# A change to a kernel

A Trainium2 kernel in Tile. Each change is traced through the code before it is run; then its result is given, and at the end why.

## The inputs

From the reference program:

~~~python
D_MODEL = 1024
BATCH = 1
SEQ = 1024
DEPTH = 2
GRID_W = 64
CTX_LEN = 256
HEAD_DIM = 64
FOURIER_GROUPS = 4
FOURIER_GROUP_CH = 64
FOURIER_W = FOURIER_GROUPS * FOURIER_GROUP_CH
G_HEADS = 8
G_KV = 2
G_GROUP = G_HEADS // G_KV
W_HEADS = 4
W_KV = 2
W_GROUP = W_HEADS // W_KV
WINDOW = 128
Q_BLOCK = 128
N_BRANCH = 3
SPLIT_SIZES = (FOURIER_W,
               G_HEADS * HEAD_DIM, G_KV * HEAD_DIM, G_KV * HEAD_DIM,
               W_HEADS * HEAD_DIM, W_KV * HEAD_DIM, W_KV * HEAD_DIM,
               N_BRANCH * D_MODEL)
IN_W = sum(SPLIT_SIZES)
ROPE_THETA = 10000.0
N_EXPERTS = 16
CAPACITY_FACTOR = 2
EXPERT_FF = D_MODEL
EPS = 1e-6
NEG_INF = -1e30
kernel_name = "hybrid_dit_fourier_gqa_window_ecmoe"
_drawn_inputs = setup_inputs
def setup_inputs(seed: int = 0) -> dict:
    key = jax.random.key(seed)
    ks = jax.random.split(key, 24)
    D, F, E = D_MODEL, EXPERT_FF, N_EXPERTS
    nrm = jax.random.normal
    f32 = jnp.float32
    return {
        "x": nrm(ks[0], (BATCH, SEQ, D), f32),
        "c": nrm(ks[1], (BATCH, D), f32),
        "ctx": nrm(ks[2], (BATCH, CTX_LEN, D), f32),
        "c_ctx": nrm(ks[3], (D,), f32),
        "w_ada": nrm(ks[4], (DEPTH, D, 6 * D), f32) * (0.5 * D ** -0.5),
        "b_ada": nrm(ks[5], (DEPTH, 6 * D), f32) * 0.01,
        "norm1_g": 1.0 + 0.05 * nrm(ks[6], (DEPTH, D), f32),
        "w_in": nrm(ks[7], (DEPTH, D, IN_W), f32) * D ** -0.5,
        "q_norm_g": 1.0 + 0.05 * nrm(ks[8], (DEPTH, HEAD_DIM), f32),
        "k_norm_g": 1.0 + 0.05 * nrm(ks[9], (DEPTH, HEAD_DIM), f32),
        "sink": 0.5 * nrm(ks[10], (DEPTH, W_HEADS), f32),
        "w_br_fourier": nrm(ks[11], (DEPTH, FOURIER_W, D), f32) * FOURIER_W ** -0.5,
        "w_br_global": nrm(ks[12], (DEPTH, G_HEADS * HEAD_DIM, D), f32) * (G_HEADS * HEAD_DIM) ** -0.5,
        "w_br_window": nrm(ks[13], (DEPTH, W_HEADS * HEAD_DIM, D), f32) * (W_HEADS * HEAD_DIM) ** -0.5,
        "w_out": nrm(ks[14], (DEPTH, D, D), f32) * D ** -0.5,
        "norm2_g": 1.0 + 0.05 * nrm(ks[15], (DEPTH, D), f32),
        "w_router": nrm(ks[16], (DEPTH, D, E), f32) * D ** -0.5,
        "w_gate_e": nrm(ks[17], (DEPTH, E, D, F), f32) * D ** -0.5,
        "w_up_e": nrm(ks[18], (DEPTH, E, D, F), f32) * D ** -0.5,
        "w_down_e": nrm(ks[19], (DEPTH, E, F, D), f32) * F ** -0.5,
        "final_g": 1.0 + 0.05 * nrm(ks[20], (D,), f32),
    }
def setup_inputs(seed=0):
    import zlib
    import numpy as np
    out = dict(_drawn_inputs(seed))
    spreads = {}
    factors = {'ctx': 3.194,
     'b_ada': 5.48,
     'norm1_g': 4.922,
     'q_norm_g': 8.0,
     'k_norm_g': 8.0,
     'sink': 8.0,
     'norm2_g': 3.54}
    for name, (base, spread) in spreads.items():
        noise = np.random.default_rng([zlib.crc32(name.encode()), seed]).standard_normal(out[name].shape)
        drawn = base * np.exp(spread * noise) if base else spread * noise
        out[name] = __import__('jax').numpy.asarray(drawn.astype(out[name].dtype))
    for name, factor in factors.items():
        out[name] = (out[name] * factor).astype(out[name].dtype)
    return out
~~~

## The kernel

This version passes the check below. Parts that the changes do not touch are left out, as marked.

~~~python
import itertools
import math
from contextlib import ExitStack
import numpy as np
import concourse.bass as bass
import concourse.tile as tile
from concourse import mybir
from concourse._compat import with_exitstack
F32 = mybir.dt.float32
F32R = mybir.dt.float32r
BF16 = mybir.dt.bfloat16
I32 = mybir.dt.int32
U32 = mybir.dt.uint32
AF = mybir.ActivationFunctionType
OP = mybir.AluOpType
# ... lines 16 to 18 left out
D = 1024
SEQ = 1024
CTX = 256
NE = 16
# ... lines 23 to 35 left out
C_SEL = 7296
# ... lines 37 to 41 left out
    hi = r(a)
    lo = r(a - hi)
# ... lines 44 to 82 left out
    for k0 in range(5):
# ... lines 84 to 89 left out
    for k0 in range(2):
# ... lines 91 to 96 left out
def f(ap):
    return ap.bitcast(F32)
# ... lines 99 to 101 left out
def hybrid_kernel(ctx, tc, x, c, ctxt, c_ctx, w_ada, b_ada, norm1_g, w_in, q_norm_g, k_norm_g,
# ... lines 103 to 105 left out
    V, S, G, PE, SP = nc.vector, nc.scalar, nc.gpsimd, nc.tensor, nc.sync
    if dbg is not None:
        V, S, G, PE, SP = (dbg.wrap(e) for e in (V, S, G, PE, SP))
    mark = dbg.mark if dbg is not None else (lambda *a: None)
    lab = dbg.lab if dbg is not None else (lambda *a: None)
# ... lines 111 to 113 left out
    misc = ctx.enter_context(tc.tile_pool(name="misc", bufs=1))
# ... lines 115 to 118 left out
    dp = ctx.enter_context(tc.tile_pool(name="dp", bufs=1, space=DRAM))
# ... lines 120 to 125 left out
            banks[name] = (bstack.enter_context(tc.tile_pool(name="ps" + name, bufs=bufs, space=PSUM)), n)
    def acc(name):
        pool, n = banks[name]
        return pool.tile([128, n], F32, name="acc" + name)
    def cut_main():
        cut(A=(2, 1024), T=(2, 512), C=(1, 512), O=(1, 512))
    def cut_attn():
        cut(S=(3, 512), T=(2, 512), O=(2, 512), X=(1, 512))
    placed = {}
    def reg(o, n, dt=F32):
        assert 0 <= o and o + n <= ASZ, (o, n)
        if (o, n, dt) not in placed:
            nm = f"a{o}_{n}_{'r' if dt == F32R else 'f'}"
            placed[o, n, dt] = nc.alloc_sbuf_tensor_at(nm, [128, n], dt, offset=slab + 4 * o).ap()
        return placed[o, n, dt]
    def regr(o, n):
        return reg(o, n, F32R)
    xd = dp.tile([SEQ, D], F32, name="xd")
    xcd = dp.tile([CTX, D], F32, name="xcd")
    hd = dp.tile([SEQ, D], F32, name="hd")
    hcd = dp.tile([CTX, D], F32, name="hcd")
# ... lines 147 to 152 left out
    ident = misc.tile([128, 128], F32, name="ident")
# ... lines 154 to 165 left out
    sinkb = misc.tile([128, 4], F32, name="sinkb")
# ... lines 167 to 172 left out
    aff48 = misc.tile([48, 512], F32, name="aff48")
    idxl = misc.tile([128, NE], I32, name="idxl")
    afl = misc.tile([128, NE], F32, name="afl")
    idxc = misc.tile([128, 4], I32, name="idxc")
    afc = misc.tile([32, NE], F32, name="afc")
    class Ring:
# ... lines 179 to 184 stand in the diff
            hi = regr(oh, kk * n).rearrange("p (k n) -> p k n", k=kk)
            raw = reg(ol, kk * n).rearrange("p (k n) -> p k n", k=kk)
            lo = regr(ol, kk * n).rearrange("p (k n) -> p k n", k=kk)
# ... lines 188 to 201 stand in the diff
        return ap.rearrange("(k p) n -> p k n", p=128)
    def mm3(*a):
        mm3_(PE, *a)
    def mm3_(PE, ps, lh, ll, rh, rl, start, stop):
        PE.matmul(ps, lhsT=lh, rhs=rh, start=start, stop=False)
        PE.matmul(ps, lhsT=lh, rhs=rl, start=False, stop=False)
# ... lines 208 to 213 stand in the diff
        return acc("T")
    def rsq(v, n, mean):
        V.tensor_scalar(v, v, mean, EPS, op0=OP.mult, op1=OP.add)
# ... lines 217 to 221 left out
        for _ in range(3):
# ... lines 223 to 234 left out
        pt = accT()
# ... lines 236 to 246 left out
    def ada(units, kk, raws, prods, accs, V=V, G=G, act=False):
# ... lines 248 to 252 left out
        def load():
            i = loaded[0]
            loaded[0] += 1
            if i < len(pieces):
                l, b, _, h = pieces[i]
                SP.dma_start(place(raws[i % len(raws)]),
                             kview(w_ada[l, 128 * kk * h:128 * kk * (h + 1), 512 * b:512 * b + 512]))
        def total(l, b, n, acc_):
            ps = accC()[0:n]
            for t, a in enumerate(acc_):
                hi, lo = t512(128, 512, F32R), t512(128, 512, F32R)
# ... lines 264 to 269 left out
        for _ in range(len(raws) - 1):
# ... lines 271 to 299 left out
        for _, d in due:
            total(*d)
    units1 = [(1, b, 2) for b in range(4)] + [(1, b, 1) for b in range(4, 12)]
    def ada_row(l, b, src, row, bg=None, n=2):
# ... lines 304 to 325 left out
    def ada_first(l, o):
# ... lines 327 to 341 left out
        for b in (0, 3, 1, 2):
            ps = accA()[0:34, 0:512]
            for k in range(8):
                if b < 3:
                    PE.matmul(ps[0:2], lhsT=c2[:, k], rhs=w[b, k // 4][:, k % 4], start=k == 0, stop=k == 7)
                else:
                    hi, lo = w[b, k // 4][k % 4 // 2]
# ... lines 349 to 363 left out
    def norm1(xt):
        nt = len(xt)
# ... lines 366 to 376 left out
    def modulate(xt, t, dst_hi, dst_lo, toff):
        nt = len(xt)
        for k in range(8):
# ... lines 380 to 386 left out
            hs = dst_hi[:, k, toff:toff + n]
# ... lines 388 to 390 left out
    def rope(ps, nh, C, Sn, dst, gain=None):
# ... lines 392 to 407 left out
    def head_rstd(ps, nh):
# ... lines 409 to 412 left out
        V.tensor_reduce(s, jk[:, :n].rearrange("p (h d) -> p h d", h=nh), axis=AX.X, op=OP.add)
        return rsq(s, nh, 1.0 / HD)
    wp = pairs([2048 * i for i in range(6)], 1024)
# ... lines 416 to 422 stand in the diff
    def layer_tables(l):
        SP.dma_start(gqk[:, 0], q_norm_g[l:l + 1, :].to_broadcast([128, 64]))
        SP.dma_start(gqk[:, 1], k_norm_g[l:l + 1, :].to_broadcast([128, 64]))
        SP.dma_start(sinkb, sink[l:l + 1, :].to_broadcast([128, 4]))
    def qtile(ps, blk, tile_i, isctx, kvonly):
        q = CQ if isctx else Q
        j = tile_i
        kj = j if isctx else j + 2
        if blk == 0:
            S.copy((FCB if isctx else FB)[:, j], ps[:, 0:256])
        if blk in (0, 1) and not kvonly:
# ... lines 434 to 449 left out
        if blk in (1, 2):
# ... lines 451 to 462 left out
            elif isctx:
                S.copy(dst, kp)
            else:
                rope(kp, 2, cs[:, j, 0], cs[:, j, 1], dst)
# ... lines 467 to 473 stand in the diff
            c0 = 512 * blk + (256 if kvonly else 0)
            n = 256 if kvonly else 512
            u = [wp.load(kview(w_in[l, 256 * i:256 * i + 256, c0:c0 + n]), 2, n) for i in range(4)]
            for j in range(nt):
# ... lines 478 to 488 stand in the diff
                    for _ in range(fills[0][2]):
                        next(fills[0][1], None)
                if j == 4 and blk == 2 and not isctx:
                    pre2()
            if blk == 1 and not isctx:
                pre2 = fourier_pre()
    def dft_pair(PE, po, YH, YL, yr, yi, cc, th, tl_, cr, ci):
        mm3_(PE, po, YH[:, yr, cc], YL[:, yr, cc], th[:, cr], tl_[:, cr], True, yi is None)
        if yi is not None:
            mm3_(PE, po, YH[:, yi, cc], YL[:, yi, cc], th[:, ci], tl_[:, ci], False, True)
    def dft_chan(PE, S, pf, bh, bl, XH, XL, a0, a1, sgn, ov, sc):
        pv = pf[:, :128 * (a1 - a0)].rearrange("p (a b) -> p a b", b=128)
# ... lines 501 to 504 left out
        S.activation(ov, pv, AF.Copy, scale=sc)
    def fourier_ctx(o):
        th, tl_ = regr(o, 512), regr(o + 512, 512)
        G.dma_start(th, consts[:, C_TCH:C_TCH + 512])
        G.dma_start(tl_, consts[:, C_TCL:C_TCL + 512])
        bh, bl = regr(o + 1024, 384), regr(o + 1408, 384)
        G.dma_start(bh, consts[:, C_BDH:C_BDH + 384])
        G.dma_start(bl, consts[:, C_BDL:C_BDL + 384])
        Y = reg(o + 1792, 512).rearrange("p (a n) -> p a n", a=2)
        YL = regr(o + 1792, 512).rearrange("p (a n) -> p a n", a=2)
        YH = regr(o + 2304, 512).rearrange("p (a n) -> p a n", a=2)
        XH = regr(o + 2816, 512).rearrange("p (a n) -> p a n", a=2)
        XL = regr(o + 3328, 512).rearrange("p (a n) -> p a n", a=2)
        FT = reg(o + 3840, 256)
        V.tensor_add(Y[:, 0], FCB[:, 0], FCB[:, 1])
        V.tensor_sub(Y[:, 1], FCB[:, 0], FCB[:, 1])
        S.copy(YH, Y)
        V.tensor_sub(YL, Y, f(YH))
        yield
# ... lines 524 to 530 stand in the diff
            yield
            dft_chan(PE, S, accT(), bh, bl, XH, XL, 0, 2, 1, FT.rearrange("p (b a) -> p a b", a=2), 1.0 / 128)
            SP.dma_start(odc[128 * ct:128 * ct + 128, :], FT)
            yield
    FYH = regr(0, 2048).rearrange("p (a n) -> p a n", a=8)
    FYL = regr(2048, 2048).rearrange("p (a n) -> p a n", a=8)
    def fourier_pre():
        AB = reg(0, 2048).rearrange("p (a n) -> p a n", a=8)
# ... lines 539 to 560 left out
    def fourier_lat(V, S, G, PE, bank):
# ... lines 562 to 567 left out
        def load(i):
            if i < len(jobs_):
                k0 = jobs_[i][1]
                th, tl_ = tabs[i] = regr(4096 + 768 * (i % 3), 384), regr(4480 + 768 * (i % 3), 384)
                G.dma_start(th, consts[:, C_TLH + 384 * k0:C_TLH + 384 * k0 + 384])
                G.dma_start(tl_, consts[:, C_TLL + 384 * k0:C_TLL + 384 * k0 + 384])
# ... lines 574 to 579 left out
        for i, (ct, k0) in enumerate(jobs_):
            cc = slice(128 * ct, 128 * ct + 128)
            yr, yi = ylist[k0]
            po = bank()[:, 0:256]
# ... lines 584 to 588 left out
            yield
            if k0 == 4:
                fv = FT.rearrange("p (b a) -> p a b", a=8)
                fm = fv[:, 7:4:-1, ::-1]
                for a0, a1, sgn, ov in ((0, 3, 1, fv[:, 0:3]), (3, 5, 1, fv[:, 3:5]), (1, 4, 2, fm)):
                    lab('four2', ct, a0)
                    dft_chan(PE, S, bank(), bh, bl, XH, XL, a0, a1, sgn, ov, 1.0 / 256)
                    if a0 != 1:
# ... lines 597 to 642 stand in the diff
        o = offs[cnt[name] % len(offs)]
        cnt[name] += 1
        return reg(o, n, dt)
    class Pin:
        def __init__(self, eng):
            self.eng = eng
# ... lines 649 to 656 stand in the diff
        last = -1
        for i in range(1, len(gs)):
            end = gs[i]["s0"] - 1
            early = gs[i - NQ]["s1"] + 1 if i >= NQ else 0
            b0 = min(max(early, int(n) - 2, last + 1), max(end - 2, early, last + 1))
            p3 = min(b0 + 1, max(end - 1, b0))
            n = max(n, p3 + 1)
            left = sum(w[i])
            lim = max(end - 4 + 1, p3 + 1)
            rt = max(rate, left / max(lim - n, 0.5))
            at = []
            for x in w[i]:
                at.append(min(int(n), max(end - 1, p3)))
                n += x / rt
            last = p3
            plan.append((b0, p3, at))
# ... lines 673 to 693 stand in the diff
            (b0, nb) = band
            g = dict(ty=ty, kv=kv, q=q, band=band, sink=sink_, masks=masks, dst=dst, row=row, col=col,
                     keys=[0, 1] + [2 + b0 + i for i in range(nb)])
            gs.append(g)
        if need_ctx:
# ... lines 699 to 708 left out
        for kv in range(2):
            if need_ctx:
                for j in range(2):
                    add(0, (kv,) * 4, CQ[:, j, 256 * kv:256 * kv + 256], (0, 0), False, {}, odc, 256 + 256 * kv, 128 * j)
# ... lines 713 to 731 stand in the diff
            g["m"] = st.tile([128, 4, 3], F32, name="m", bufs=4)
            g["us"] = units(g)
# ... lines 734 to 744 stand in the diff
            for h in range(4):
                us += [(h, 256 + 128 * b0 + 512 * i, min(512, 128 * nb - 512 * i)) for i in range((nb + 3) // 4)]
                us.append((h, 0, 256))
            return us
        def smax(g, u):
            lab('smax', g['i'], u)
# ... lines 751 to 757 stand in the diff
            pend[(ns[0] - 1) % 3] = g["a", u] = (a, lambda: rmax(g, u))
        def rmax(g, u):
            if ("a", u) not in g:
                return
            a, _ = g.pop(("a", u))
            lab('rmax', g['i'], u)
            h, k0, n = g["us"][u]
            V.tensor_reduce(g["m"][:, h, u % g["nu"]:u % g["nu"] + 1], a[:, :n], axis=AX.X, op=OP.max)
        def mdiag(g):
            lab('mdiag', g['i'])
            m = g["m"]
            for i in range(1, g["nu"]):
                V.tensor_max(m[:, :, 0], m[:, :, 0], m[:, :, i])
            if g["sink"]:
                V.tensor_max(m[:, :, 0], m[:, :, 0], sink8)
            g["mr"] = mrs[:, g["i"] % 6]
            V.tensor_copy(g["mr"], m[:, :, 0])
        def mrow(g):
            lab('mrow', g['i'])
            b = sbank()
            for h in range(4):
                PE.transpose(b[0:1, 128 * h:128 * h + 128], f(g["mr"])[:, h:h + 1], ident)
            S.copy(g["qm"][64:65], b[0:1])
        def scores(g, t):
            lab('scores', g['i'], t)
# ... lines 783 to 796 stand in the diff
                          rhs=maskb[:, 1 - mk][:, None, :].to_broadcast([128, 4, 128]),
                          start=False, stop=True, skip_group_check=True)
            p = ring("p", 512)
            S.activation(p, s, AF.Exp, scale=sc)
            g["p", t] = p
        def pv(g, t):
            lab('pv', g['i'], t)
            O, p = OB[g["i"] % 2], g.pop(("p", t))
            last = t == len(g["keys"]) - 1
            for h0, h1 in spans(g):
                c = slice(128 * h0, 128 * h1)
                PE.matmul(O[0:65, c], lhsT=VT[:, g["keys"][t], 2 * g["ty"] + g["kv"][h0], 0:65], rhs=p[:, c],
                          start=t == 0 and h0 == 0, stop=last, skip_group_check=True)
# ... lines 810 to 815 left out
        def outp(g):
            lab('outp', g['i'])
            u, O = ring("u", 512), OB[g["i"] % 2]
            S.copy(u[0:65], O[0:65])
            if g["sink"]:
                V.tensor_add(u[64:65], u[64:65], g["es"][64:65])
            d, c = g["dst"], slice(g["col"], g["col"] + 128)
            j, h0 = g["col"] // 128 + (8 if d is odc else 0), (g["row"] - 256) // 64
            g["rd"] = st.tile([16, 32], F32, name="rd", bufs=4)
            g["rdd"], row = [x[j, h0:h0 + 4].rearrange("h q -> (h q)") for x in (rdd, sdd)]
# ... lines 826 to 829 left out
        def recip(g):
            lab('recip', g['i'])
# ... lines 832 to 840 stand in the diff
        steps = [(g, t) for g in gs for t in range(len(g["keys"]))]
        acts = [[] for _ in range(len(steps) + 12)]
        n0 = 0
        for g in gs:
            g["s0"] = n0
            n0 += len(g["keys"])
            g["s1"] = n0 - 1
# ... lines 848 to 884 stand in the diff
                acts[min(b0 + 0, p3)].append(lambda g=g: prep2(g))
                acts[p3].append(lambda g=g: prep3(g))
                for u, n in enumerate(at):
                    acts[n].append(lambda g=g, u=u: smax(g, u))
                    first[n + 1].append(lambda g=g, u=u: rmax(g, u))
                md = min(at[-1] + 1, g["s0"] - 1)
                acts[md].append(lambda g=g: mdiag(g))
                acts[min(md + 1, g["s0"] - 1)].append(lambda g=g: mrow(g))
            if g["sink"]:
# ... lines 894 to 911 stand in the diff
        t = 1 if isctx else 0
# ... lines 913 to 927 stand in the diff
        def loads():
            def part(k0, k1):
                SP.dma_start(OR[:, k0:k1], odx[128 * k0:128 * k1, c0:c0 + N].rearrange("(k p) n -> p k n", p=128))
            part(0, 2)
            raw, hi, lo = reg(RW + 512, 512), regr(RW, 512), regr(RW + 512, 512)
            for p in (0, 32):
                SP.dma_start(raw[p:p + 6, :N].rearrange("p (j q) -> p j q", q=128),
# ... lines 935 to 938 left out
            for k in range(8):
# ... lines 940 to 942 left out
                if k >= 2:
                    rb = accT()[:, :N]
                    p, q = 32 * (k // 5), 128 * ((k - 2) % 3)
                    for h in (hi, lo):
                        PE.matmul(rb, lhsT=sel[p:p + 6, q:q + 128], rhs=h[p:p + 6, :N], start=h is hi, stop=h is lo)
                    V.tensor_mul(a, a, rb)
                S.copy(OH[:, k], a)
                V.tensor_sub(OL[:, k], a, f(OH[:, k]))
                yield
        def rows_in():
            SP.dma_start(g1b, modd[l][t:t + 1, 2048:3072].to_broadcast([128, 1024]))
# ... lines 954 to 968 stand in the diff
                    def gate(dt, k):
                        mm3(pss[dt][:, 0:N], wh[:, k, dd[dt]], wl[:, k, dd[dt]], HH[:, k], HL[:, k], k == 0, k == 7)
# ... lines 971 to 974 left out
                    for dt in range(2):
                        gp, bp = pss[dt][:, 0:N], pss[dt][:, 512:512 + N]
# ... lines 977 to 994 left out
        def out_proj(nxt):
            un = [wm.load(kview(w_out[l, :, 256 * db:256 * db + 256]), 8, 256) for db in range(2)]
            if nxt:
                nxt[0]()
                ld = nxt[1]()
            for db in range(4):
                dd = slice(256 * db, 256 * db + 256)
                wh, wl = un[db] if db < 2 else wm.load(kview(w_out[l, :, dd]), 8, 256)
# ... lines 1003 to 1015 left out
        def tail():
# ... lines 1017 to 1050 left out
        def soften(lg, i0, i1):
# ... lines 1052 to 1062 left out
            for i in range(n):
                PE.transpose(pt[0:NE, 128 * i:128 * i + 128], af[:, i], ident)
            V.tensor_copy(affdst[:, 128 * i0:128 * i1], pt[0:NE, :128 * n])
        def finish(wlast):
            late_ = [wlast.load(kview(w_out[l, :, 256 * db:256 * db + 256]), 8, 256) for db in (2, 3)] if isctx else None
# ... lines 1068 to 1074 stand in the diff
            def out(i, db):
                dd = slice(256 * db, 256 * db + 256)
                wh, wl = un[db]
                ps = accA()[:, 0:256]
                for k in range(8):
                    mm3(ps, MH[:, k, 128 * i:128 * i + 128], ML[:, k, 128 * i:128 * i + 128], wh[:, k], wl[:, k],
                        k == 0, k == 7)
                yt = t512(128, 512)[:, 0:256]
                V.tensor_mul(yt, ps, g1b[:, dd])
                V.tensor_add(xs[i][:, dd], xs[i][:, dd], yt)
            def p1(i):
                norm2((i,), s2, hs)
            def p2(i):
                route(i, lg, hs)
            def p3(i):
                soften(lg, i, i + 1)
            plan = ("02 03 00 01 p10 10 11 p20 12 13 p11 p30 p21 p31" if isctx else
                    "00 10 01 11 02 03 p10 12 13 p11 p20 20 21 p21 p30 22 23 p12 30 p31 31 p22 32 33 p13 p32 p23 p33")
            for z in plan.split():
                if z[0] == "p":
# ... lines 1095 to 1101 stand in the diff
            s = slice(8 * q, 8 * q + 8)
            V.max(out=v[:, s], in_=a)
            V.max_index(out=vi[:, s], in_max=v[:, s], in_values=a)
            if q < cap // 8 - 1:
                V.match_replace(out=a, in_to_replace=v[:, s], in_values=a, imm_value=-1.0)
            yield
# ... lines 1108 to 1121 left out
        pt = accT()
# ... lines 1123 to 1127 left out
    affc = misc.tile([NE, 256], F32, name="affc")
# ... lines 1129 to 1131 left out
        for _ in topk(affc, NE, 32, topc, PV):
            pass
        v, vf = topc[:, 0:32], topc[:, 64:96]
        pt = accT()
# ... lines 1136 to 1141 left out
    def gather(dst, src, idx, G=G):
        G.indirect_dma_start(out=dst, out_offset=None, in_=src,
                             in_offset=bass.IndirectOffsetOnAxis(ap=idx, axis=0))
    def scatter_add(dst, src, idx):
        G.indirect_dma_start(out=dst, out_offset=bass.IndirectOffsetOnAxis(ap=idx, axis=0),
                             in_=src, in_offset=None, compute_op=OP.add)
    def moe_lat(l):
# ... lines 1149 to 1153 left out
        raw = [reg(b + 1024, 1024)] * 2
# ... lines 1155 to 1160 left out
        def first(e):
# ... lines 1162 to 1164 left out
        for e in range(NE):
            i2 = e % 2
            gather(raw[i2], hd, idxl[:, e:e + 1])
            for q in range(2):
# ... lines 1169 to 1171 left out
                pv = pt.rearrange("p (k n) -> p k n", k=4)
# ... lines 1173 to 1208 left out
        t0 = 0
# ... lines 1210 to 1227 left out
        S.activation(jk, xsel, AF.Square, accum_out=ss)
        y = rsq(ss, 1, 1.0 / D)
        V.scalar_tensor_tensor(xsel, xsel, y, gf, op0=OP.mult, op1=OP.mult)
        G.indirect_dma_start(out=out[0], out_offset=bass.IndirectOffsetOnAxis(ap=idxl[:, NE - 1:NE], axis=0),
                             in_=xsel, in_offset=None)
# ... lines 1233 to 1238 left out
        raw = [reg(b + 2048 + 1024 * i, 1024) for i in range(2)]
# ... lines 1240 to 1242 left out
        X = [regr(b + 7168 + 2560 * i, 2560).rearrange("p (k n) -> p k n", k=8) for i in range(2)]
        ST = [regr(b + 12288, 2560).rearrange("p (k n) -> p k n", k=8)] * 2
        ada_o = [b + 14848 + 512 * i for i in range(5)]
        fill = ada(units1[6:], 1, ada_o[0:2], ada_o[2:3], ada_o[3:5],
                   Pin(V), Pin(G))
# ... lines 1248 to 1330 left out
        for _ in fill:
# ... lines 1332 to 1351 left out
    for l in range(2):
        need_ctx = l == 0
        xsrc = x[0] if l == 0 else xd
        csrc = ctxt[0] if l == 0 else xcd
# ... lines 1356 to 1371 left out
        for _ in norm1(ct):
# ... lines 1373 to 1376 left out
        for _ in modulate(ct, 1, CH, CL, 0):
# ... lines 1378 to 1380 left out
        def tokens_a():
            mark('n1', l)
            yield from na
            yield from modulate(xa, 0, LH, LL, 0)
            spill(0, LH, LL, 0, 512)
            xb.extend(rows(xsrc[768:1024, :], xo[0:2], G))
        def tokens_b():
            yield from norm1(xb)
# ... lines 1389 to 1394 stand in the diff
        for _ in ta:
# ... lines 1396 to 1404 stand in the diff
        fills = [iter(())] * 3
# ... lines 1406 to 1431 stand in the diff
            for n in range(3):
                at(n, lambda p=prev: steps(p, 1))
            at(3, lambda p=prev: steps(p, 99))
            fill = fills[i]
            for n in range(0 if i == 0 else 3, 10):
                at(n, lambda f_=fill, k=4 if i < 2 else 2: steps(f_, k))
            if i == len(chunks) - 1:
# ... lines 1439 to 1441 left out
            gates(hooks)
            if i + 1 < len(chunks):
                out_proj(chunks[i + 1])
                mark('tail', l, i)
                prev = tail()
            else:
                for _ in top:
                    pass
# ... lines 1450 to 1457 stand in the diff
            moe_both(l)
        else:
            for _ in topk(aff48[32:48], NE, 128, top48[32:48]):
                pass
# ... lines 1462 to 1464 left out
_INS = ['x', 'c', 'ctx', 'c_ctx', 'w_ada', 'b_ada', 'norm1_g', 'w_in', 'q_norm_g', 'k_norm_g', 'sink',
# ... lines 1466 to 1468 left out
def kernel(**inputs):
# ... lines 1470 to 1476 left out
    for name in _INS + ['consts']:
        a = make_consts() if name == 'consts' else _np.ascontiguousarray(inputs[name])
        arrays[f"in_{name}_dram"] = a
        args.append(nc.dram_tensor(f"in_{name}_dram", a.shape, _mybir.dt.from_np(a.dtype), kind="ExternalInput").ap())
    for i, (shape, dtype) in enumerate(_OUTS):
        dt = _mybir.dt.from_np(_np.dtype(dtype))
        args.append(nc.dram_tensor(f"out_{i}_dram", shape, dt, kind="ExternalOutput").ap())
# ... lines 1484 to 1488 left out
~~~

## The check

Each version is built for the chip and then run in the instruction-level simulator with its race detector on. The run must end, and the outputs must be finite and agree with the reference within bounds. A version can fail by a data race, a semaphore race, a deadlock, NaN or inf, wrong values, a read of memory that it has not written, or a refusal by the build. The simulator fills memory that was never written with NaN and refuses most reads of bytes that still belong to an earlier tile. Tile gives a tile its slot at its first write; tiles of one tag take their slots in the order in which the code first writes them, while other ready work may be reordered; a deadlock over slots is found when the kernel is built. The race detector takes semaphore waits and drains, with what follows from them, as order. Queue order serves between TensorE's matmuls and transposes, except in the row-tile case below; on another engine it does not order a compute instruction's write after an earlier compute instruction's read, whatever the distance. It also counts as data races, when nothing orders them, two engines on one PSUM bank and 32-partition quadrant, reads included; two matmuls from different row tiles of one tiling mode into one bank and quadrant; and two Pool instructions in which different Q7 cores both read or both write the same 16 partitions, the cores being counted from each operand's start partition. A wait on an engine's compute instruction covers its earlier compute instructions. Most reads of SBUF or PSUM bytes last written under another tensor's name are refused, padding included.

## Change 1, to the kernel above

~~~diff
--- before.py
+++ after.py
@@ -179,6 +179,11 @@
         def __init__(self, hi, lo, n):
             self.hi, self.lo, self.n, self.i = list(hi), list(lo), n, 0
         def load(self, src, kk, n, pool=0):
+            hi, lo, split = self.begin(src, kk, n, pool)
+            for _ in split:
+                pass
+            return hi, lo
+        def begin(self, src, kk, n, pool=0, V=V, S=S, G=G):
             assert kk * n <= self.n
             oh, ol = self.hi[self.i % len(self.hi)], self.lo[self.i % len(self.lo)]
             self.i += 1
@@ -188,14 +193,16 @@
             for dst, s in (src if isinstance(src, list) else [(slice(0, kk), src)]):
                 SP.dma_start(raw[:, dst], s)
             step = max(1, 1024 // n)
-            for k in range(0, kk, step):
-                c = slice(k, min(k + step, kk))
-                S.copy(hi[:, c], raw[:, c])
-                if k // step < pool:
-                    G.tensor_tensor(lo[:, c], raw[:, c], f(hi[:, c]), op=OP.subtract)
-                else:
-                    V.tensor_sub(lo[:, c], raw[:, c], f(hi[:, c]))
-            return hi, lo
+            def split():
+                for k in range(0, kk, step):
+                    c = slice(k, min(k + step, kk))
+                    S.copy(hi[:, c], raw[:, c])
+                    if k // step < pool:
+                        G.tensor_tensor(lo[:, c], raw[:, c], f(hi[:, c]), op=OP.subtract)
+                    else:
+                        V.tensor_sub(lo[:, c], raw[:, c], f(hi[:, c]))
+                    yield
+            return hi, lo, split()
     def pairs(offs, n):
         return Ring(offs, [o + n for o in offs], n)
     def kview(ap):
@@ -208,6 +215,8 @@
         PE.matmul(ps, lhsT=ll, rhs=rh, start=False, stop=stop)
     def accA():
         return acc("A")
+    def accP():
+        return acc("O")
     def accC():
         return acc("C")
     def accT():
@@ -416,7 +425,7 @@
     O_Q, O_V, O_K, O_F, O_FC, O_CQ, O_H = 12288, 18432, 23552, 26112, 28160, 28672, 30208
     Q = reg(O_Q, 6144).rearrange("p (j n) -> p j n", j=8)
     CQ = reg(O_CQ, 1536).rearrange("p (j n) -> p j n", j=2)
-    VT = reg(O_V, 5120).rearrange("p (j h n) -> p j h n", j=10, h=4)
+    VT = reg(O_V, 2640).rearrange("p (j h n) -> p j h n", j=10, h=4)
     KZ = reg(O_K, 2560).rearrange("p (j n) -> p j n", j=10)
     FB = reg(O_F, 2048).rearrange("p (j n) -> p j n", j=8)
     FCB = reg(O_FC, 512).rearrange("p (j n) -> p j n", j=2)
@@ -467,7 +476,7 @@
             h0 = 2 * (blk - 1)
             vv = vp.rearrange("p (h d) -> p h d", h=2)
             S.copy(VT[:, kj, h0:h0 + 2, 0:64], vv)
-    def project(l, hh, hl, nt, isctx, kvonly, fills=()):
+    def project(l, hh, hl, nt, isctx, kvonly, fills=(), front=None):
         fills = list(fills)
         done = 0
         for blk in ((1, 2) if kvonly else (0, 1, 2)):
@@ -478,11 +487,13 @@
                 while fills and fills[0][0] <= done:
                     for _ in fills.pop(0)[1]:
                         pass
-                ps = accA()
+                ps = accP()
                 for k in range(8):
                     wh, wl = u[k // 2]
                     mm3(ps[:, 512 - n:512], hh[:, k, 128 * j:128 * j + 128], hl[:, k, 128 * j:128 * j + 128],
                         wh[:, k % 2], wl[:, k % 2], k == 0, k == 7)
+                    if front and blk == 2 and j >= 4:
+                        next(front, None)
                 qtile(ps[:, 0:512], blk, j, isctx, kvonly)
                 done += 1
                 if fills:
@@ -524,7 +535,7 @@
         for ct in range(2):
             cc = slice(128 * ct, 128 * ct + 128)
             for k0 in range(2):
-                po = acc("C" if k0 else "O")[:, 0:256]
+                po = acc("S")[:, 0:256]
                 dft_pair(PE, po, YH, YL, k0, None, cc, th, tl_, slice(256 * k0, 256 * k0 + 256), None)
                 S.copy(XH[:, k0], po)
                 V.tensor_sub(XL[:, k0], po, f(XH[:, k0]))
@@ -597,46 +608,62 @@
                         yield
                 SP.dma_start(od[128 * ct:128 * ct + 128, :], FT)
                 yield
-    KS = [O_H + 2560 * i for i in range(4)]
+    O_VF, O_L = O_V + 2640, O_H + 8192
     KT = {}
     def k2fill(n):
         return consts[0:64, None, C_K2:C_K2 + 128].to_broadcast([64, n, 128])
-    def build_k(ty, slots, V, S, G, PE, banks_):
-        hl = [(regr(o, 1280), regr(o + 1280, 1280)) for o in slots]
+    def places(parts):
+        ps = [(k0, n, regr(o, n)) for k0, n, o in parts]
+        def at(k, n):
+            for k0, m, ap in ps:
+                if k0 <= k and k + n <= k0 + m:
+                    return ap[:, k - k0:k - k0 + n]
+            raise AssertionError((k, n))
+        at.parts = ps
+        return at
+    for kv in range(2):
+        KT[0, kv] = [places([(0, 256, O_VF + 512 * kv + 256 * i)] +
+                            [(256 + 512 * m, 512, O_H + 1024 * (4 * kv + 2 * i + m)) for m in range(2)]) for i in range(2)]
+        KT[1, kv] = [places([(0, 1280, O_L + 1280 * (2 * kv + i))]) for i in range(2)]
+    def build_k(ty, V, S, G, PE, bank):
         for kv in range(2):
-            KT[ty, kv] = hl[kv]
-            G.dma_start(hl[kv][1][64:128].rearrange("p (a n) -> p a n", n=128), k2fill(10))
-        parts = [(pt, t0, t1) for pt, (t0, t1) in zip(banks_, ((0, 4), (4, 8), (8, 10)))]
-        for pt, t0, t1 in parts:
+            for _, n, ap in KT[ty, kv][1].parts:
+                G.dma_start(ap[64:128].rearrange("p (a n) -> p a n", n=128), k2fill(n // 128))
+        todo = []
+        for t0, t1 in ((2, 6), (6, 10), (0, 2)):
+            n, d = 128 * (t1 - t0), 128 * t0
+            box = []
+            def split(n=n, d=d, box=box):
+                if not box:
+                    return
+                pt = box.pop()
+                lab('bk', ty)
+                for kv in range(2):
+                    hi, a = KT[ty, kv][0](d, n), slice(64 * kv, 64 * kv + 64)
+                    S.copy(hi[0:64], pt[a, :n])
+                    if ty == 0:
+                        V.tensor_copy(hi[64:128], pt[a, :n])
+                    else:
+                        S.copy(hi[64:128], pt[a, :n])
+                for kv in range(2):
+                    a = slice(64 * kv, 64 * kv + 64)
+                    V.tensor_sub(KT[ty, kv][1](d, n)[0:64], pt[a, :n], f(KT[ty, kv][0](d, n)[a]))
+            pt = bank(split)
+            box.append(pt)
             lab('bk', ty)
             for t in range(t0, t1):
                 PE.transpose(pt[:, 128 * (t - t0):128 * (t - t0) + 128], KZ[:, t, 128 * ty:128 * ty + 128], ident)
+            todo.append(split)
+            yield
+            if len(todo) > 1:
+                todo[-2]()
+                yield
+        todo[-1]()
         yield
-        for kv in range(2):
-            hi, lo = hl[kv]
-            a = slice(64 * kv, 64 * kv + 64)
-            for pt, t0, t1 in parts:
-                lab('bk', ty)
-                n, d = 128 * (t1 - t0), slice(128 * t0, 128 * t1)
-                S.copy(hi[0:64, d], pt[a, :n])
-                if ty == 0:
-                    V.tensor_copy(hi[64:128, d], pt[a, :n])
-                else:
-                    S.copy(hi[64:128, d], pt[a, :n])
-            yield
-        for kv in range(2):
-            hi, lo = hl[kv]
-            a = slice(64 * kv, 64 * kv + 64)
-            for pt, t0, t1 in parts:
-                lab('bk', ty)
-                n, d = 128 * (t1 - t0), slice(128 * t0, 128 * t1)
-                V.tensor_sub(lo[0:64, d], pt[a, :n], f(hi[a, d]))
-            yield
-    A_O = O_H + 10240
-    RINGS = {"p": [A_O, A_O + 512, A_O + 5120, A_O + 5632] + [10752 + 512 * i for i in range(3)],
-             "es": [O_K, O_K + 512, A_O + 1024], "u": [O_K + 1536, O_K + 2048],
-             "qs": [O_F, O_F + 512, O_F + 1024, A_O + 4096],
-             "qm": [O_F + 1536, O_FC, A_O + 4608, O_K + 1024]}
+    RINGS = {"p": [O_H + 512 + 1024 * i for i in range(7)],
+             "es": [O_L + 5120 + 512 * i for i in range(3)], "u": [O_K + 1536, O_K + 2048],
+             "qs": [O_VF + 1024, O_F, O_F + 512, O_F + 1024],
+             "qm": [O_VF + 1536, O_F + 1536, O_FC, O_K + 1024]}
     cnt = {k: 0 for k in RINGS}
     def ring(name, n, dt=F32):
         offs = RINGS[name]
@@ -649,8 +676,8 @@
         def __getattr__(self, name):
             fn = getattr(self.eng, name)
             return lambda *a, **k: tc.keep_in_program_order(fn(*a, **k))
-    def attention(l, need_ctx):
-        attend(need_ctx, *(Pin(e) for e in (V, S, G, PE)))
+    def attention(need_ctx):
+        return attend(need_ctx, *(Pin(e) for e in (V, S, G, PE)))
     def pace(gs, w):
         plan, n, have = [None], 0.0, 0.0
         rate = 1.05 * sum(map(sum, w[1:])) / gs[-1]["s0"]
@@ -673,21 +700,13 @@
         return plan
     NQ = len(RINGS["qs"])
     def attend(need_ctx, V, S, G, PE):
-        cut_attn()
         def qmfill(o):
             G.dma_start(regr(o, 512)[64:128].rearrange("p (a n) -> p a n", n=128), k2fill(4))
-        for o in RINGS["qm"][0:3]:
-            qmfill(o)
-        X = acc("X")
-        SB = [acc("S") for _ in range(3)]
+        X, SB, ST, OB = [], [], [], []
         ns = [0]
-        ST = [acc("T") for _ in range(2)]
-        OB = [acc("O") for _ in range(2)]
         sc = HD ** -0.5
         sink8 = st.tile([128, 4], F32, name="sink8")
         junk = st.tile([128, 1], F32, name="junk")
-        V.tensor_scalar_mul(sink8, sinkb, 1.0 / sc)
-        G.memset(VT[:, :, :, 64:65], 1.0)
         nst = [0]
         gs = []
         def add(ty, kv, q, band, sink_, masks, dst, row, col):
@@ -713,19 +732,21 @@
             for j in range(8):
                 add(0, (kv,) * 4, Q[:, j, 256 * kv:256 * kv + 256], (0, 8), False, {}, od, 256 + 256 * kv, 128 * j)
         pend = [None] * 3
-        def sbank():
+        def sbank(reader=None):
             i = ns[0] % 3
             ns[0] += 1
             if pend[i]:
                 pend[i][1]()
                 pend[i] = None
+            if reader:
+                pend[i] = (SB[i], reader)
             return SB[i]
         def spans(g):
             return ((0, 4),) if g["kv"][0] == g["kv"][3] else ((0, 2), (2, 4))
         def prep(g):
             lab('prep', g['i'])
             for h in range(4):
-                PE.transpose(X[0:64, 128 * h:128 * h + 128], g["q"][:, 64 * h:64 * h + 64], ident)
+                PE.transpose(X[0][0:64, 128 * h:128 * h + 128], g["q"][:, 64 * h:64 * h + 64], ident)
             qs = ring("qs", 512, F32R)
             qm = ring("qm", 512, F32R)
             g["qs"], g["qm"] = qs, qm
@@ -734,11 +755,11 @@
             g["nu"] = len(g["us"]) // 4
         def prep2(g):
             lab('prep', g['i'])
-            S.copy(g["qs"][0:64], X[0:64])
-            S.copy(g["qm"][0:64], X[0:64])
+            S.copy(g["qs"][0:64], X[0][0:64])
+            S.copy(g["qm"][0:64], X[0][0:64])
         def prep3(g):
             lab('prep', g['i'])
-            V.tensor_sub(g["qs"][64:128], X[0:64], f(g["qs"][0:64]))
+            V.tensor_sub(g["qs"][64:128], X[0][0:64], f(g["qs"][0:64]))
         def units(g):
             b0, nb = g["band"]
             us = []
@@ -751,7 +772,7 @@
             h, k0, n = g["us"][u]
             a = sbank()
             mk = [(m, 256 + 128 * kt - k0) for kt, m in g["masks"].items()] if k0 else []
-            PE.matmul(a[:, :n], lhsT=g["qs"][:, 128 * h:128 * h + 128], rhs=KT[g["ty"], g["kv"][h]][0][:, k0:k0 + n],
+            PE.matmul(a[:, :n], lhsT=g["qs"][:, 128 * h:128 * h + 128], rhs=KT[g["ty"], g["kv"][h]][0](k0, n),
                       start=True, stop=not mk)
             for i, (m, c) in enumerate(mk):
                 PE.matmul(a[:, c:c + 128], lhsT=identb, rhs=maskb[:, m], start=False, stop=i == len(mk) - 1)
@@ -783,14 +804,13 @@
             s = ST[nst[0] % 2]
             nst[0] += 1
             kt = g["keys"][t]
-            k = slice(128 * kt, 128 * kt + 128)
             mk = g["masks"].get(kt - 2) if kt >= 2 else None
             sp = spans(g)
             for h0, h1 in sp:
                 kh, k2 = KT[g["ty"], g["kv"][h0]]
                 c = slice(128 * h0, 128 * h1)
-                PE.matmul(s[:, c], lhsT=kh[:, k], rhs=g["qs"][:, c], start=h0 == 0, stop=False, skip_group_check=True)
-                PE.matmul(s[:, c], lhsT=k2[:, k], rhs=g["qm"][:, c], start=False,
+                PE.matmul(s[:, c], lhsT=kh(128 * kt, 128), rhs=g["qs"][:, c], start=h0 == 0, stop=False, skip_group_check=True)
+                PE.matmul(s[:, c], lhsT=k2(128 * kt, 128), rhs=g["qm"][:, c], start=False,
                           stop=mk is None, skip_group_check=True)
             if mk is not None:
                 PE.matmul(s.rearrange("p (h n) -> p h n", h=4), lhsT=identb,
@@ -832,9 +852,10 @@
             V.reciprocal(g["rd"], g["rd"])
             SP.dma_start(g["rdd"].rearrange("(a b) -> a b", b=32), g["rd"])
         mix = []
-        for off, part in ((0.9, [g for g in gs if len(g["keys"]) == 2]),
-                          (0.8, [g for g in gs if 2 < len(g["keys"]) <= 5]), (0.5, [g for g in gs if len(g["keys"]) > 5])):
-            mix += [((k + off) / len(part), len(mix) + k, g) for k, g in enumerate(part)]
+        for off, end, part in ((0.9, 1.0, [g for g in gs if len(g["keys"]) == 2]),
+                               (1.3, 0.6, [g for g in gs if 2 < len(g["keys"]) <= 5]),
+                               (0.5, 1.0, [g for g in gs if len(g["keys"]) > 5])):
+            mix += [(end * (k + off) / len(part), len(mix) + k, g) for k, g in enumerate(part)]
         gs = [g for _, _, g in sorted(mix, key=lambda z: z[:2])]
         for i, g in enumerate(gs):
             g["i"] = i
@@ -848,37 +869,8 @@
         plan = pace(gs, [[n / 512 for _, _, n in units(g)] for g in gs])
         first = [[] for _ in acts]
         for i, g in enumerate(gs):
-            nu = len(units(g))
             if i == 0:
-                fill = fourier_lat(V, S, G, PE, sbank)
-                next(fill)
-                t0 = g["ty"]
-                S.activation(junk, sink8[:, 0:1], AF.Exp)
-                bk = build_k(t0, KS[0:2], V, S, G, PE, ST + OB)
-                next(bk)
-                prep(g)
-                prep2(g)
-                prep3(g)
-                next(bk)
-                if t0:
-                    next(bk)
-                bk1 = build_k(1 - t0, KS[2:4], V, S, G, PE, [OB[1]] + SB[1:])
-                for u in range(nu):
-                    smax(g, u)
-                    if u == 3 and not t0:
-                        next(bk)
-                    if u in (4, 8 - 2 * t0):
-                        next(bk)
-                    if u % 3 == 2 and u > 3:
-                        next(fill)
-                    rmax(g, u)
-                for _ in bk:
-                    pass
-                mdiag(g)
-                mrow(g)
-                for _ in bk1:
-                    pass
-                qmfill(RINGS["qm"][3])
+                assert g["ty"] == 0 and len(g["keys"]) == 10
             else:
                 b0, p3, at = plan[i]
                 acts[b0].append(lambda g=g: prep(g))
@@ -894,18 +886,76 @@
                 acts[g["s1"]].append(lambda g=g: esum(g))
             acts[g["s1"] + 4].append(lambda g=g: outp(g))
             acts[g["s1"] + 9].append(lambda g=g: recip(g))
-        for n in range(len(steps) + 12):
-            if n < len(steps):
-                scores(*steps[n])
-            for x in first[n] + acts[n]:
-                x()
-            if n % 2 == 2 - 1:
-                next(fill, None)
-            if 3 <= n < len(steps) + 3:
-                pv(*steps[n - 3])
+        g0 = gs[0]
+        def front():
+            X.append(acc("X"))
+            SB.extend(acc("S") for _ in range(3))
+            V.tensor_scalar_mul(sink8, sinkb, 1.0 / sc)
+            G.memset(VT[:, :, :, 64:65], 1.0)
+            qmfill(RINGS["qm"][0])
+            bk = build_k(0, V, S, G, PE, sbank)
+            next(bk)
+            prep(g0)
+            yield
+            prep2(g0)
+            next(bk)
+            yield
+            prep3(g0)
+            for _ in bk:
+                yield
+            for u in range(len(units(g0))):
+                smax(g0, u)
+                yield
+                if u:
+                    rmax(g0, u - 1)
+            rmax(g0, u)
+            mdiag(g0)
+            yield
+            yield
+            mrow(g0)
+            yield
+        def main(hooks):
+            ST.extend(acc("T") for _ in range(2))
+            OB.extend(acc("O") for _ in range(2))
+            S.activation(junk, sink8[:, 0:1], AF.Exp)
+            for o in RINGS["qm"][1:3]:
+                qmfill(o)
+            fill = fourier_lat(V, S, G, PE, sbank)
+            next(fill)
+            bk1 = build_k(1, V, S, G, PE, sbank)
+            kind1 = max(g["s1"] for g in gs if g["ty"] == 1)
+            assert min(g["s0"] for g in gs if g["ty"] == 1) >= 20
+            for n in range(len(steps) + 4):
+                if n < len(steps):
+                    scores(*steps[n])
+                for x in first[n] + acts[n]:
+                    x()
+                if 1 <= n <= 7:
+                    next(bk1, None)
+                if n == 8:
+                    qmfill(RINGS["qm"][3])
+                if n > 8 and n % 2 == 1:
+                    next(fill, None)
+                if n == kind1 + 6:
+                    hooks["stage"](G)
+                if n == max(kind1 + 12, len(steps) - 30):
+                    for _ in fill:
+                        pass
+                    ld = hooks["weights"](V, S)
+                    next(ld)
+                if n >= len(steps) - 12:
+                    next(ld, None)
+                if 3 <= n < len(steps) + 3:
+                    pv(*steps[n - 3])
+            for _ in ld:
+                pass
+            return [x for a in acts[len(steps) + 4:] for x in a]
+        return front(), main
     O_XS, O_P4 = 12288, 16384
     wm = Ring([0, 9216], [3072, 6144], 3072)
-    sel = regr(46080, 384)
+    O_HH, O_RW = O_L, O_P4 + 16384
+    O_GB = O_RW + 3072
+    sel = regr(O_RW + 5120, 384)
     def merge(l, ci, src, dst, h2d, isctx, affdst):
         N = 256 if isctx else 512
         nt = N // 128
@@ -913,15 +963,15 @@
         c0 = 0 if isctx else 512 * ci
         odx = odc if isctx else od
         rdx = rdd[8:10] if isctx else rdd[4 * ci:4 * ci + 4]
-        HH, HL, OH, OL, MH, ML = (regr(O_P4 + 4096 * i, 8 * N).rearrange("p (k n) -> p k n", k=8) for i in range(6))
-        RW = O_P4 + 24576
+        HH, HL, OH, OL, MH, ML = (regr(o, 8 * N).rearrange("p (k n) -> p k n", k=8)
+                                  for o in [O_HH, O_HH + 4096] + [O_P4 + 4096 * i for i in range(4)])
+        RW, GB = O_RW, O_GB
         SG = RW + 1024
-        GB = SG + 2048
         xs = [reg(O_XS + 1024 * i, 1024) for i in range(nt)]
         g1b, G2b = reg(GB, 1024), reg(GB + 1024, 1024)
         s2b = g1b
-        OR = reg(O_P4 + 12288, 8 * N).rearrange("p (k n) -> p k n", k=8)
-        def stage():
+        OR = reg(O_P4 + 4096, 8 * N).rearrange("p (k n) -> p k n", k=8)
+        def stage(G=G):
             for k in range(0, 8, 2):
                 G.dma_start(HH[:, k:k + 2], hTd[ci][0][:, k:k + 2])
                 G.dma_start(HL[:, k:k + 2], hTd[ci][1][:, k:k + 2])
@@ -954,15 +1004,25 @@
             SP.dma_start(G2b, modd[l][t:t + 1, 4096:5120].to_broadcast([128, 1024]))
             for i in range(nt):
                 SP.dma_start(xs[i], src[c0 + 128 * i:c0 + 128 * i + 128, :])
+        def piece(n):
+            dp_, b = n // 3, n % 3
+            wb, kb = ((w_br_fourier, 2), (w_br_global, 4), (w_br_window, 2))[b]
+            g0 = 1536 + 1024 * b + 256 * dp_
+            return [(slice(0, 8), kview(w_in[l, :, g0:g0 + 256])),
+                    (slice(8, 8 + kb), kview(wb[l, :, 256 * dp_:256 * dp_ + 256]))], 8 + kb, 256, 1 if isctx else 0
+        early = []
+        def weights(V, S):
+            ld = [wm.begin(*piece(n), V=V, S=S) for n in range(2)]
+            yield
+            for hi, lo, split in ld:
+                early.append((hi, lo))
+                yield from split
         def gates(hooks):
             for dp_ in range(4):
-                cc = slice(256 * dp_, 256 * dp_ + 256)
                 m32 = [reg(SG + 1024 + 512 * dt, 512)[:, :N] for dt in range(2)]
                 k0 = 0
-                for b, (wb, kb) in enumerate(((w_br_fourier, 2), (w_br_global, 4), (w_br_window, 2))):
-                    g0 = 1536 + 1024 * b + 256 * dp_
-                    wh, wl = wm.load([(slice(0, 8), kview(w_in[l, :, g0:g0 + 256])),
-                                      (slice(8, 8 + kb), kview(wb[l, :, cc]))], 8 + kb, 256, 1 if isctx else 0)
+                for b, kb in enumerate((2, 4, 2)):
+                    wh, wl = early.pop(0) if early else wm.load(*piece(3 * dp_ + b))
                     dd = [slice(128 * dt, 128 * dt + 128) for dt in range(2)]
                     pss = [accA() for _ in range(2)]
                     last = 3 * dp_ + b == 11
@@ -1068,7 +1128,7 @@
             un = [wm.load(kview(w_out[l, :, 256 * db:256 * db + 256]), 8, 256) for db in (0, 1)]
             un += late_ or [wlast.load(kview(w_out[l, :, 256 * db:256 * db + 256]), 8, 256) for db in (2, 3)]
             s2 = reg(RW, 1024)
-            hs = [reg(O_P4 + 12288 + 1024 * i, 1024) for i in range(nt)]
+            hs = [reg(O_P4 + 4096 + 1024 * i, 1024) for i in range(nt)]
             SP.dma_start(s2, modd[l][t:t + 1, 3072:4096].to_broadcast([128, 1024]))
             SP.dma_start(wrt_, kview(w_router[l]))
             lg = acc("O")
@@ -1095,7 +1155,7 @@
                     (p1, p2, p3)[int(z[1]) - 1](int(z[2]))
                 else:
                     out(int(z[0]), int(z[1]))
-        return stage, loads, rows_in, gates, out_proj, tail, finish
+        return stage, loads, rows_in, gates, out_proj, tail, finish, weights
     def topk(a, np_, cap, vv, V=V):
         v, vi, vf = vv[:, 0:cap], vv[:, cap:2 * cap].bitcast(U32), vv[:, 2 * cap:3 * cap]
         for q in range(cap // 8):
@@ -1389,6 +1449,8 @@
             yield from modulate(xb, 0, LH, LL, 512)
             spill(1, LH, LL, 512, 512)
         mark('projc', l)
+        cut_attn()
+        front, attn = attention(need_ctx)
         wp.i = 0 if need_ctx else 4
         ta = tokens_a()
         project(l, CH, CL, 2, True, not need_ctx, [(99, ta, 1)])
@@ -1396,9 +1458,18 @@
             pass
         mark('proj', l)
         project(l, LH, LL, 8, False, False,
-                [(4, tokens_b(), 3)] + ([(10, fourier_ctx(19456), 1)] if need_ctx else []))
+                [(4, tokens_b(), 3)] + ([(10, fourier_ctx(19456), 1)] if need_ctx else []), front)
+        for _ in front:
+            pass
         mark('attn', l)
-        attention(l, need_ctx)
+        chunks = [merge(l, ci, xsrc, xd, hd, False, aff48[32 * ci:32 * ci + 16, :]) for ci in range(2)]
+        if need_ctx:
+            chunks.append(merge(l, 2, csrc, xcd, hcd, True, affc))
+        def ahead(G):
+            chunks[0][0](G)
+            for p in (0, 32):
+                G.dma_start(sel[p:p + 6], consts[0:6, C_SEL:C_SEL + 384])
+        late = attn({"stage": ahead, "weights": chunks[0][7]})
         if stop == (l, "attn"):
             return
         cut_main()
@@ -1406,26 +1477,20 @@
         if l == 0:
             todo = [(0, b, 2) for b in (4, 5, 8, 9, 6, 7, 10, 11)] + units1[:6]
             fills = [ada(u, 2, [O_XS + 1024 * i for i in range(2)], [O_XS + 1024 * i for i in range(2, 4)],
-                         [44032 + 512 * i for i in range(4)], act=True)
+                         [O_GB + 512 * i for i in range(4)], act=True)
                      for u in (todo[:8], todo[8:], [])]
         top = topk(aff48, 48, 128, top48) if need_ctx else topk(aff48[0:16], NE, 128, top48[0:16])
-        chunks = [merge(l, ci, xsrc, xd, hd, False, aff48[32 * ci:32 * ci + 16, :]) for ci in range(2)]
-        if need_ctx:
-            chunks.append(merge(l, 2, csrc, xcd, hcd, True, affc))
         def steps(g, n):
             for _ in range(n):
                 next(g, None)
-        for p in (0, 32):
-            G.dma_start(sel[p:p + 6], consts[0:6, C_SEL:C_SEL + 384])
-        chunks[0][0]()
         prev = iter(())
-        for i, (_, _, rows_in, gates, out_proj, tail, finish) in enumerate(chunks):
+        for i, (_, _, rows_in, gates, out_proj, tail, finish, _) in enumerate(chunks):
             mark('merge', l, i)
             hooks = [lambda: None] * 12
             if i == 0:
                 ld = chunks[0][1]()
                 steps(ld, 2)
-                hooks[0] = lambda: steps(ld, 99)
+                hooks[0] = lambda: (steps(ld, 99), [x() for x in late])
             def at(n, *fs):
                 old = hooks[n]
                 hooks[n] = lambda: (old(), [g() for g in fs])
@@ -1450,8 +1515,8 @@
                 if need_ctx:
                     route_lat()
                 mark('finish', l)
-                finish(Ring([26624, 30720], [34816, 38912], 2048) if need_ctx else
-                       Ring([O_P4, O_P4 + 2048], [O_P4 + 4096, O_P4 + 6144], 2048))
+                finish(Ring([O_HH + 2048, O_HH + 6144], [O_P4 + 10240, O_P4 + 14336], 2048) if need_ctx else
+                       Ring([O_HH, O_HH + 2048], [O_HH + 4096, O_HH + 6144], 2048))
         mark('route', l)
         if need_ctx:
             mark('moe', l)
~~~

### Trace

1. Hunks in the diff's order.
   - `Ring.begin` defers the hi/lo split of a load. `accP` uses tag "O".
   - `VT` shrinks from 5120 to 2640 words at 18432. `project` gains `front`, and its accumulator moves to "O".
   - `fourier_ctx` uses tag "S". `places`/`build_k` split the K tables. `RINGS` offsets move, and `O_VF`=21072, `O_L`=38400.
   - `attention` becomes a generator `front` plus a function `main`. `qmfill` is spread over both. Mix offsets change.
   - In merge, HH/HL go to 38400, the rest to 16384..32768, RW to 32768, GB to 35840 and `sel` to 37888. `weights` and `piece` are new.
   - In the driver, `cut_attn` comes earlier, and stage and weights are hooked into `main`.

2. PSUM under `cut_attn`: S 3, T 2, O 2, X 1 make 8 banks. Can `fourier_ctx` starve against the three kept S tiles? Its fill has deadline 10. It takes its first step after done=5, and `while fills and fills[0][0] <= done` drains it at done=10. `front` starts at blk 2, j=4 (done=20), so its acc("S") tiles are first written before `SB`. `OB` and `ST` are made in `main`, after all `accP` and `accT` uses of the projection. No slot cycle.

3. `VT` stride is 66: kj occupies 18432+264*kj. `fourier_ctx(19456)` runs to 23552. Blk 1 j=0 writes kj=2 at 18960..19224, below 19456. j=1 writes kj=3, heads 0 and 1, at 19224..19356. Later tiles come after the drain. PV reads 0:65, and column 64 comes from the memset in `front`. Closed.

4. K tables of kind 0: latent parts lie at 30208+1024*i, 512 wide; context parts at 21072..22096. `hh[:, k, 128 * j:...]` uses 1024 tokens per k, so if LH starts at O_H (its line is left out) the parts cover tokens 0..511. With `j >= 4`, the remaining project reads are tokens 512..1023. Closed on that basis. The p ring takes 30720+1024*i, the other half, in `main` only. The wp loads of blk 2 are numbers 20..23, slots 2..5 (4096..12288), clear of FYH/FYL.

5. `build_k` yields six times: T0, T1, split0, T2, split1, split2. `if 1 <= n <= 7` gives seven nexts, enough. A bank reused early runs its pending reader through `pend`, and `box` makes the second call a no-op. `scores` reads kind 1 only at s0 >= 20 by the assert: the first window group sorts at 0.6*1.3/8 = 0.0975, after global groups at 0.031 and 0.094, so s0=20; the `smax` of that group reads kind 1 earlier, from about step 6 by `pace`, when `sbank` has already run the pending splits through `pend`. This also fits 8 latent window groups.

6. qm slots are [22608, 27648, 28160, 24576]. `front` fills slot 0 only, `main` fills 1 and 2 at its start, and slot 3 at n == 8, because 24576..25088 lies in KZ (tiles 4 and 5), still needed by `build_k(1)`. In layer 0 g0 takes slot 0, g1 slot 1, g2 slot 2 and g3 slot 3. g3 has s0=25 and its `mrow` is paced past step 8. Layer 0 holds.

7. Does layer 1 also start at slot 0? `cnt = {k: 0 for k in RINGS}` stands at function level, before `for l in range(2)`. `ring` does `offs[cnt[name] % len(offs)]` and `cnt[name] += 1`. Neither `attention`, the new `front`, nor `main` resets it. Layer 0 groups: 16 global latent, 4 global context, 8 window latent, and 2 window context (CQ has 768 columns, 256 of them window q; the adding lines are left out). That is 30 calls, and 30 mod 4 = 2. Unless a left-out line resets `cnt`, layer 1 g0 gets slot 2 (28160) and g1 slot 3.

8. Did the old order tolerate this? It filled slots 0..2 before `prep(g)`, then slot 3 after g0's `mrow` and before any other prep. Starting at slot 2 was safe, so a passing old version does not imply a reset.

9. New order, layer 1, g0 in slot 2. `front` runs prep2 (rows 0:64), then `mrow`: `S.copy(g["qm"][64:65], b[0:1])`, the row maximum. `main` then runs `for o in RINGS["qm"][1:3]: qmfill(o)`, whose `regr(o, 512)[64:128]` includes row 64 of slot 2. Tile orders the DMA after the copy, so the constant replaces the maximum. `scores(g0, 0)` then uses `rhs=g["qm"][:, c]` against `k2`, and `S.activation(p, s, AF.Exp, scale=sc)` has no other shift.

10. Size of the unshifted exponent: the q and k gains carry factor 8, and head_rstd normalises each head. A 64-term product has spread near 8*8*8 = 512, times 1/8 gives 64. Over 512 query columns by 128 keys some values pass 200, above the fp32 exp limit near 88. A constant in the row cannot stand in for the per-query maximum, so Exp gives inf at the first key tile of layer 1.

11. A second fault from the same offset. g1 has b0 = max(0, -2, 0) = 0, so prep and prep2 run at n=0 and write slot 3, words 24576..25088, partitions 0:64. `bk1` first advances at n=1 and transposes KZ tiles 2..5. Tiles 4 and 5 then hold bytes last written under the qm name, so the transposes read query data in place of keys. This comes after the Exp of step 0. The fill at n == 8 could also overwrite g1's row 64, depending on when its `mrow` runs.

12. Remaining places. `sel` at 37888..38272 sits past the last kind 0 part (37376..37888) and before O_L. HH/HL at 38400..46592 are staged at kind1+6, after kind 1 keys and es are done (outp at s1+4). wm fills 0..12288 after `for _ in fill: pass`. `late` returns the recip calls past len(steps)+4 and hook 0 runs them. No fault here.

13. Weighing. Banks, K halves and weight prefetch close. The qm ring position in layer 1 does not: met first is g0's lost maximum and Exp overflow at step 0, next the KZ read at step 1. Both rest on no reset of `cnt` in left-out lines; none is printed. Expected is inf on the way, with wrong values as the near alternative if an inf in p does not stop the run.

Verdict before the run: it produces NaN or inf (chance of passing: 30 in 100).

### Result

The version read memory that it had not written, or went out of bounds.

~~~text
RuntimeError: Attempt to read data for sbuf tensor a26112_2048_f_108 (id: 30) accessed memory that's potentially conflicting with
  - a26624_512_r_2497 (line 139, id: 383)
~~~

## Trying a fix

The refused read goes through `FB` (26112, 2048 words). The bytes at 26624, 512 words, belong to qs slot 2, `O_F + 512`. Step 7 finds `cnt` carried into layer 1: 30 calls leave both four-slot rings at slot 2. It follows only qm. In `project`, `next(front, None)` runs inside the matmul loop at j=4, so `prep2(g0)` writes the qs slot before `pre2()`, which likely reads `FB`. The change moved g0 ahead of that read; only slot 0 (22096) lies outside `FB`. The same offset gives the two qm faults of steps 9 and 11, as `front` fills qm slot 0 alone. Each layer's g0 must take slot 0 of both rings, so a reset in `attend`, before `front` runs, mends all of them; filling more slots early would not.

~~~diff
--- before.py
+++ after.py
@@ -703,4 +703,5 @@
         def qmfill(o):
             G.dma_start(regr(o, 512)[64:128].rearrange("p (a n) -> p a n", n=128), k2fill(4))
+        cnt.update((k, 0) for k in RINGS)
         X, SB, ST, OB = [], [], [], []
         ns = [0]
~~~

Layer 1 now starts as layer 0 does: g0 uses 22096 and 22608, outside `FB`, and slots 1 to 3 are first used in `main`. Layer 0 is unchanged and no space is added. Left over is a fault hidden behind this one: the left-out Fourier places against the weight prefetch, or a race in the new PSUM order. The recounted places close, so passing is likely. Chance of passing: 77 in 100.

The patched version passed the check.

The patch cures the fault: the passing run, in the simulator and not on a chip, bears out the missing reset. It does not show by itself which line read `FB`. The try takes "30 calls" from step 7 as a fact, though that count rests on left-out lines. It also gives as the ground of both qm faults that "`front` fills qm slot 0 alone"; step 11's KZ read comes from g1 writing slot 3. No overlap is given up.

## Why change 1 failed

The deciding rule is the checker's: most reads of bytes last written under another tensor's name are refused. Before the change, `prep(g)` ran only after the projection and the first `next(fill)`. That version passed with three of its four qs slots inside `FB`, so `FB` had most likely been consumed by then, and such a slot was harmless wherever the counter stood. The bodies of `fourier_pre` and most of `fourier_lat` are left out, so the reader may also be that first step of `fourier_lat`; the missing reset is the cause with either reader.

If `pre2` is the reader, a chip would be harmed too: by program order the query data replaces two Fourier input tiles, 2 and 3, before they are read.

The trace in hindsight. Step 7 decided it: the unreset `cnt` and 30 mod 4 = 2 agree with the message. The trace followed only the qm ring and never placed the qs slot inside `FB`. Step 13 is false where it says "met first is g0's lost maximum". The run stopped at the `FB` read, which, if `pre2` makes it at blk 2, j=4, precedes all of `main`.

The second faults of steps 9 and 11, the `qmfill` over row 64 of slot 2 and g1's qm over KZ tiles 4 and 5, follow from the printed code and the carried counter but were not reached. The patched version has neither, since g0 and g1 take slots 0 and 1. Step 6's "g3 has s0=25" should be 24, since g0 and g1 have 10 keys each and g2, the first window group, has 4; step 7's group count rests on left-out lines, as does step 4's place of LH.

To carry over. When the first group's preparation moves ahead into a projection that still needs its buffers, compute every ring's starting slot for each layer from the carried counter, and compare each slot's range with the tensors still to be read.
